# A change to a kernel

A Trainium2 kernel in Tile. Each change is traced through the code before it is run; then its result is given, and at the end why.

## The inputs

From the reference program:

~~~python
D_MODEL = 1024
BATCH = 1
SEQ = 512
DEPTH = 1
ROPE_THETA = 10000.0
EPS = 1e-6
Q_BLOCK = 128
MLA_HEADS = 4
MLA_Q_RANK = 256
MLA_KV_RANK = 256
MLA_NOPE_DIM = 128
MLA_ROPE_DIM = 64
MLA_V_DIM = 128
DIFF_HEADS = 4
DIFF_QK_DIM = 64
DIFF_V_DIM = 2 * DIFF_QK_DIM
MIX_WIDTH = MLA_HEADS * MLA_V_DIM + DIFF_HEADS * DIFF_V_DIM
IN_SPLITS = (MLA_Q_RANK, MLA_KV_RANK, MLA_ROPE_DIM,
             DIFF_HEADS * 2 * DIFF_QK_DIM, DIFF_HEADS * 2 * DIFF_QK_DIM, DIFF_HEADS * DIFF_V_DIM)
IN_COLS = sum(IN_SPLITS)
N_GROUPS = 4
EXPERTS_PER_GROUP = 8
N_EXPERTS = N_GROUPS * EXPERTS_PER_GROUP
TOP_K = 2
D_EXPERT = 512
MOE_BLOCK = 128
MEM_LEN = 256
HEAD_DIM = 64
N_HEADS = D_MODEL // HEAD_DIM
N_KV_GROUPS = 4
HEADS_PER_GROUP = N_HEADS // N_KV_GROUPS
CMP_BLOCK = 32
CMP_STRIDE = 16
SEL_BLOCK = 64
SEL_TOP_N = 16
WINDOW = 512
SEL_Q_CHUNK = 16
CONV_CH = D_MODEL
CONV_WIDTH = 31
X_HEADS = 4
X_HEAD_DIM = D_MODEL // X_HEADS
D_FF = int(math.ceil(8 * D_MODEL / 3 / 256)) * 256
def setup_inputs(seed=0):
    out = dict(first_inputs(seed))
    for name, value in second_inputs(seed + 1).items():
        if name != "x":
            out[name + "_2"] = value
    return out
def setup_inputs(seed=0):
    import zlib
    import numpy as np
    out = dict(_drawn_inputs(seed))
    spreads = {}
    factors = {'norm1_g': 8.0,
     'q_a_norm_g': 8.0,
     'kv_a_norm_g': 8.0,
     'lambda_q1': 8.0,
     'lambda_q2': 3.873,
     'subln_g': 8.0,
     'norm2_g': 3.931,
     'b_router_group': 6.704,
     'b_router_expert': 7.667,
     'norm_mix_g_2': 6.523,
     'conv_dw_b_2': 12.44,
     'conv_ln_g_2': 23.568,
     'conv_ln_b_2': 22.421,
     'cmp_pos_2': 3.44,
     'norm_x_g_2': 182.685,
     'norm_ffn_g_2': 11.589,
     'final_norm_g_2': 22.832}
    for name, (base, spread) in spreads.items():
        noise = np.random.default_rng([zlib.crc32(name.encode()), seed]).standard_normal(out[name].shape)
        drawn = base * np.exp(spread * noise) if base else spread * noise
        out[name] = __import__('jax').numpy.asarray(drawn.astype(out[name].dtype))
    for name, factor in factors.items():
        out[name] = (out[name] * factor).astype(out[name].dtype)
    return out
~~~

## The kernel

This version passes the check below. Parts that the changes do not touch are left out, as marked.

~~~python
import math
from contextlib import ExitStack
import numpy as np
import concourse.bass as bass
import concourse.tile as tile
from concourse import mybir
from concourse.bass import ds
from concourse._compat import with_exitstack
F32 = mybir.dt.float32
F32R = mybir.dt.float32r
I32 = mybir.dt.int32
AF = mybir.ActivationFunctionType
OP = mybir.AluOpType
AX = mybir.AxisListType
PSUM = bass.MemoryType.PSUM
S, D, P = 512, 1024, 128
# ... lines 17 to 41 left out
    before = (np.arange(P)[:, None] < np.arange(P)[None, :]).astype(f)
# ... lines 43 to 49 left out
        self.tc, self.nc, self.A, self.dbg = tc, tc.nc, A, dbg or {}
# ... lines 51 to 53 left out
    def uid(self, s):
        self.n += 1
        return f"{s}_{self.n}"
# ... lines 57 to 59 left out
def bcast(ap, n=P):
    return bass.AP(tensor=ap.tensor, offset=ap.offset, ap=[[0, n]] + [list(x) for x in ap.ap])
def tokmajor(ap):
    return ap.rearrange("(t p) d -> p t d", p=P)
def split_from(K, hi, lo, src, scale=1.0, bias=None):
    nc = K.nc
    if bias is None:
        nc.scalar.activation(hi, src, AF.Copy, scale=scale)
        nc.vector.scalar_tensor_tensor(lo, src, scale, hi.bitcast(F32), op0=OP.mult, op1=OP.subtract)
# ... lines 69 to 72 left out
def load_w(K, pool, src, c0, c1, eng=None, rawpool=None):
    nc = K.nc
    kt = src.shape[0] // P
# ... lines 76 to 80 left out
    (eng or nc.sync).dma_start(raw, src[:, c0:c1].rearrange("(k p) c -> p k c", p=P))
# ... lines 82 to 84 left out
    K.lo_eng.tensor_tensor(lo, raw, hi.bitcast(F32), op=OP.subtract)
    return hi, lo
def rms_rows(K, pool, xt, n, gain, out, eps_rows, add=None):
# ... lines 88 to 94 left out
    if add is not None:
        for j in range(2):
            c = slice(j * n // 2, (j + 1) * n // 2)
# ... lines 98 to 102 left out
def to_feature_major(K, psum, src, hh, hl, t):
    nc = K.nc
    for g in range(ND // 4):
        pt = psum.tile([P, 4, P], F32, tag="tr", name=K.uid("tr"))
        for j in range(4):
            nc.tensor.transpose(pt[:, j, :], src[:, (4 * g + j) * P:(4 * g + j + 1) * P], K.ident)
# ... lines 109 to 112 left out
class Modulation:
    def __init__(self, K, pool, wpool, cs, chunk):
        self.K, self.wpool, self.cs, self.chunk, self.k = K, wpool, cs, chunk, 0
# ... lines 116 to 119 left out
        K, k, c = self.K, self.k, self.chunk
# ... lines 121 to 124 left out
    def sums(self, psum, m, out):
        for j in range(4):
            pb = psum.tile([P, 512], F32, tag="mm", name=self.K.uid("modb"))
            self.K.nc.tensor.matmul(pb[:m], self.K.ones[:, :m], self.acc[:, j * 512:(j + 1) * 512], start=True, stop=True)
            out(j, pb[:m])
def rope_tile(K, wk, ps, src_ps, scale):
# ... lines 131 to 133 left out
    pr = ps.tile([P, 512], F32, tag="mm", name=K.uid("pr"))
    nc.tensor.matmul(pr, K.rot, x, start=True, stop=True)
    y = wk.tile([P, S], F32, tag="ry", name=K.uid("ry"))
    nc.vector.tensor_tensor(y, pr, K.sinT, op=OP.mult)
    nc.gpsimd.tensor_tensor(x, x, K.cosT, op=OP.mult)
    nc.vector.tensor_tensor(x, x, y, op=OP.add)
    return x
def stack_q(K, x, i, dst, scale=1.0):
    a = slice(64 * i, 64 * i + 64)
    b = slice(64 - 64 * i, 128 - 64 * i)
    K.nc.scalar.activation(dst[a], x[a], AF.Copy, scale=scale)
    K.nc.vector.scalar_tensor_tensor(dst[b], x[a], scale, dst[a].bitcast(F32), op0=OP.mult, op1=OP.subtract)
def stack_k(K, x, i, dh, dl):
    nc = K.nc
    a = slice(64 * i, 64 * i + 64)
    b = slice(64 - 64 * i, 128 - 64 * i)
# ... lines 150 to 153 left out
def project(K, ps, wh, wl, c, hh, hl, f0=0):
    kt = wh.shape[1]
    pz = ps.tile([P, 512], F32, tag="mm", name=K.uid("pz"))
    for k in range(kt):
        mm3(K.nc, pz, wh[:, k, c:c + P], wl[:, k, c:c + P], hh[:, f0 + k], hl[:, f0 + k], k == 0, k == kt - 1)
    return pz
def project_rows(K, out, hh, hl, t, wh, wl, f0=0, kt=ND):
    ts_ = slice(t * P, (t + 1) * P)
    for k in range(kt):
        mm3(K.nc, out, hh[:, f0 + k, ts_], hl[:, f0 + k, ts_], wh(k), wl(k), k == 0, k == kt - 1)
def softmax_rows(K, wk, pscore, mn, n=S):
# ... lines 165 to 170 left out
def transpose_rows(K, pst, p, PT, t, nb=NT):
# ... lines 172 to 175 left out
def phase_a1(K, pp, ps, pst, cs, dpool, modd):
    tc, nc, A = K.tc, K.nc, K.A
    T = {}
    w_in = A["w_in"][0]
    K.cosT = pp.tile([P, S], F32, name="cosT")
    K.sinT = pp.tile([P, S], F32, name="sinT")
    K.rot = pp.tile([P, P], F32, name="rot")
# ... lines 183 to 192 left out
    with tc.tile_pool(name="a_h", bufs=1) as ph, tc.tile_pool(name="a_w", bufs=2) as wp:
        hh = ph.tile([P, ND, S], F32R, name="hh")
        hl = ph.tile([P, ND, S], F32R, name="hl")
        with tc.tile_pool(name="a_norm", bufs=1, reuse_waits="tile") as pn:
# ... lines 197 to 200 left out
            def out1(j, pb):
                s = slice((j % 2) * 512, (j % 2 + 1) * 512)
# ... lines 203 to 220 left out
        with tc.tile_pool(name="a_proj", bufs=2, reuse_waits="tile") as wk:
# ... lines 222 to 242 left out
            for j in range(2):
                wh, wl = load_w(K, wp, w_in, 256 * j, 256 * j + 256)
                for t in range(NT):
                    pz = ps.tile([P, 512], F32, tag="mm", name=K.uid("pz"))
                    project_rows(K, pz[:, :256], hh, hl, t, lambda k: wh[:, k], lambda k: wl[:, k])
                    jk = wk.tile([P, 256], F32, tag="jk", name=K.uid("jk"))
                    nc.scalar.activation(jk, pz[:, :256], AF.Square, accum_out=ssq[:, j, t:t + 1])
                    nc.vector.tensor_copy(cqkv[:, t, 256 * j:256 * j + 256], pz[:, :256])
# ... lines 251 to 266 left out
            for j in range(2):
                mod_steps(2)
                wh, wl = load_w(K, wp, w_in, 1600 + 256 * j, 1856 + 256 * j)
                for t in range(NT):
                    pz = ps.tile([P, 512], F32, tag="mm", name=K.uid("pz"))
                    project_rows(K, pz[:, :256], hh, hl, t, lambda k: wh[:, k], lambda k: wl[:, k])
                    nc.vector.tensor_copy(dv[:, t, 256 * j:256 * j + 256], pz[:, :256])
# ... lines 274 to 288 left out
def phase_up(K, T, pa, ps):
    tc, nc, A = K.tc, K.nc, K.A
# ... lines 291 to 294 left out
    with tc.tile_pool(name="a_up", bufs=1, reuse_waits="tile") as pu:
# ... lines 296 to 313 left out
        for t in range(NT):
            pz = ps.tile([P, 512], F32, tag="mm", name=K.uid("pz"))
            pzv = pz.rearrange("p (h c) -> p h c", c=P)
# ... lines 317 to 329 left out
def phase_a2(K, T, mh, ml, ps, pst, lam, lam_init):
    tc, nc, A = K.tc, K.nc, K.A
    with tc.tile_pool(name="a_aw", bufs=2, reuse_waits="tile") as wk:
# ... lines 333 to 335 left out
        def diff_head(h):
            PT = wk.tile([P, NT, S], F32, tag="PT", name=K.uid("PT"))
            for t in range(NT):
                ts_ = slice(t * P, (t + 1) * P)
# ... lines 340 to 350 left out
            po = ps.tile([P, NT, P], F32, tag="mm", name=K.uid("po"))
            for t in range(NT):
                for j in range(NT):
                    nc.tensor.matmul(po[:, t, :], PT[:, j, t * P:(t + 1) * P], T["dv"][:, j, h * P:(h + 1) * P],
                                     start=(j == 0 and t == 0), stop=(j == NT - 1), skip_group_check=True)
# ... lines 356 to 367 left out
        def mla_head(h):
            qh, ql, kh, kl = T["qk"][h]
            PT = wk.tile([P, NT, S], F32, tag="PT", name=K.uid("PT"))
            for t in range(NT):
                ts_ = slice(t * P, (t + 1) * P)
# ... lines 373 to 380 left out
            po = ps.tile([P, 512], F32, tag="mm", name=K.uid("po"))
# ... lines 382 to 387 left out
def phase_a(K, R, mid, ctx, st_b, dpool, modd):
    tc, nc, A = K.tc, K.nc, K.A
    with ExitStack() as st:
        ps = st.enter_context(tc.tile_pool(name="a_ps", bufs=3, space=PSUM))
# ... lines 392 to 401 left out
        for j, n in enumerate(("lambda_q1", "lambda_k1", "lambda_q2", "lambda_k2")):
# ... lines 403 to 411 left out
        with ExitStack() as sm:
# ... lines 413 to 430 left out
            pc = sc.enter_context(tc.tile_pool(name="c_const", bufs=1, reuse_waits="tile"))
            C = a3_consts(K, pc, modd)
# ... lines 433 to 443 left out
def expert_slab(K, pool, e, j):
    src = K.A[("w_expert_gate", "w_expert_up", "w_expert_down")[j // 2]][0, e]
    n = src.shape[0] // 2
    sl = pool.tile([P, n // P, src.shape[1]], F32, tag="raw", name=K.uid("ew"))
    K.nc.sync.dma_start(sl, src[(j % 2) * n:(j % 2 + 1) * n].rearrange("(k p) c -> p k c", p=P))
# ... lines 449 to 452 left out
    nc, A = K.nc, K.A
# ... lines 454 to 466 left out
def phase_a3a(K, R, mh, ml, ps, modd):
    tc, nc, A = K.tc, K.nc, K.A
    X = R["X"]
    with tc.tile_pool(name="c_mix", bufs=1, reuse_waits="tile") as pm, \
# ... lines 471 to 475 left out
        for j in range(4):
            c = slice(256 * j, 256 * j + 256)
            wh, wl = load_w(K, wp, A["w_out"][0], 256 * j, 256 * j + 256, rawpool=R["ring"])
            for t in range(NT):
                pz = ps.tile([P, 512], F32, tag="mm", name=K.uid("pz"))
                project_rows(K, pz[:, :256], mh, ml, t, lambda k: wh[:, k], lambda k: wl[:, k])
                tmp = pm.tile([P, 256], F32, tag="res", bufs=2, name=K.uid("res"))
                nc.vector.tensor_tensor(tmp, pz[:, :256], gate1[:, c], op=OP.mult)
                nc.gpsimd.tensor_tensor(X[:, t, c], X[:, t, c], tmp, op=OP.add)
def phase_a3b(K, R, ps, pst, g2, sh2, wr, br):
    tc, nc, A = K.tc, K.nc, K.A
    X = R["X"]
    with tc.tile_pool(name="c_nrm", bufs=1, reuse_waits="tile") as pm:
        for t in range(NT):
# ... lines 490 to 502 left out
            pl = ps.tile([P, 512], F32, tag="mm", name=K.uid("pl"))
# ... lines 504 to 508 left out
def routing(K, R, pb, ps):
    tc, nc, A = K.tc, K.nc, K.A
    L = R["L"]
    v, gp = nc.vector, nc.gpsimd
    with tc.tile_pool(name="r_work", bufs=1, reuse_waits="tile") as w:
        it = w.tile([P, 32], F32, name="it32")
        gp.iota(it, pattern=[[1, 32]], base=0, channel_multiplier=0, allow_small_or_imprecise_dtypes=True)
        before = w.tile([P, P], F32, name="before")
# ... lines 517 to 563 left out
        pr = ps.tile([P, 512], F32, tag="mm", name=K.uid("rank"))
        first = True
        for t in range(NT + 1):
            o = pr[:, 32 * t:32 * t + 32]
            for u in range(t):
                nc.tensor.matmul(o, K.ones, oh[:, u], start=first, stop=(t == NT and u == NT - 1), skip_group_check=True)
                first = False
            if t < NT:
                nc.tensor.matmul(o, before, oh[:, t], start=first, stop=False, skip_group_check=True)
# ... lines 573 to 582 left out
        for j, (ohj, ij) in enumerate(((oh1, i1), (oh2, i2))):
# ... lines 584 to 608 left out
        for j in range(4):
            pt = ps.tile([P, 512], F32, tag="mm", name=K.uid("row"))
# ... lines 611 to 614 left out
def phase_b(K, R):
    tc, nc, A = K.tc, K.nc, K.A
    v, gp = nc.vector, nc.gpsimd
    with ExitStack() as st:
# ... lines 619 to 622 left out
        pmm = st.enter_context(tc.tile_pool(name="e_ps", bufs=4, space=PSUM))
        pst = st.enter_context(tc.tile_pool(name="e_pst", bufs=2, space=PSUM))
        pcb = st.enter_context(tc.tile_pool(name="e_pcb", bufs=2, space=PSUM))
# ... lines 626 to 633 left out
        def gather(base, n, xg):
            sl = wk.tile([P, 2, NT], F32, tag="sl", name=K.uid("sl"))
            if isinstance(base, int):
# ... lines 637 to 644 left out
            for f in range(0, ND, 2):
                px = pst.tile([P, 2, 256], F32, tag="tr", name=K.uid("px"))
                for j in range(2):
                    fs = slice((f + j) * P, (f + j + 1) * P)
                    for t in range(NT):
                        nc.tensor.matmul(px[:, j, :n], R["H2h"][:, t, fs], oh[:, t, :n],
                                         start=(t == 0 and j == 0), stop=False, skip_group_check=True)
                        nc.tensor.matmul(px[:, j, :n], R["H2l"][:, t, fs], oh[:, t, :n],
                                         start=False, stop=(t == NT - 1), skip_group_check=True)
# ... lines 654 to 667 left out
        def weights(e):
            if isinstance(e, int):
# ... lines 670 to 674 left out
            for name in ("w_expert_gate", "w_expert_up", "w_expert_down"):
                src = A[name][0, ds(e, 1)].rearrange("a k c -> (a k) c")
                c = src.shape[1]
                for j in range(0, src.shape[0] // P, 1024 // c):
                    sl = wk.tile([P, 1024 // c, c], F32, tag="ov", bufs=1, name=K.uid("ov"))
                    n = 1024 // c * P
                    nc.sync.dma_start(sl, src[j * P:j * P + n].rearrange("(k p) c -> p k c", p=P))
# ... lines 682 to 685 left out
        def ffn(xg, experts, ohT, ws):
# ... lines 687 to 690 left out
            for _ in range(2):
                pz = pmm.tile([P, 512], F32, tag="mm", name=K.uid("eg"))
                for k in range(ND):
                    for i in range(ne):
                        nc.tensor.matmul(pz[64 * i:64 * i + 64], xg[:, k, 64 * i:64 * i + 64], next(rows_[i]),
                                         start=(k == 0), stop=(k == ND - 1))
                pgu.append(pz)
# ... lines 698 to 701 left out
            times_sig2(K, sg[:n], pg[:n], sg[:n])
# ... lines 703 to 710 left out
            pys = [pmm.tile([P, 512], F32, tag="mm", name=K.uid("ey")) for c in range(2)]
# ... lines 712 to 718 left out
            for c in range(2):
                cs = slice(512 * c, 512 * c + 512)
# ... lines 721 to 724 left out
        def combine(parts):
            for t in range(NT):
                for c in range(2):
                    cs = slice(512 * c, 512 * c + 512)
                    pc = pcb.tile([P, 512], F32, tag="cb", name=K.uid("cb"))
                    for i, (ohT, yh, yl, n) in enumerate(parts):
                        o = ohT[:n, t * P:(t + 1) * P]
                        nc.tensor.matmul(pc, o, yh[:n, cs], start=(i == 0), stop=False)
                        nc.tensor.matmul(pc, o, yl[:n, cs], start=False, stop=(i == len(parts) - 1))
                    v.tensor_tensor(X[:, t, cs], X[:, t, cs], pc, op=OP.add)
        nov = nc.values_load(ti[0:1, NTAB:NTAB + 1], min_val=0, max_val=NTAB,
                             skip_runtime_bounds_check_because="a count of blocks made above")
        with tc.For_i(0, nov, 1) as i:
            o = wk.tile([P, 1], F32, tag="offi", bufs=1, name="offi")
            v.tensor_copy(o, off[:, ds(i, 1)])
            sp = wk.tile([P, 1], F32, tag="spi", bufs=1, name="spi")
            v.tensor_tensor(sp, itp[:, 0:1], o, op=OP.add)
            xg = wk.tile([P, ND, P], F32, tag="xg", bufs=3, name="xgo")
            gather(o, 64, [xg])
            ohT, ws = scatter_rows(sp, 64)
            e = nc.values_load(ti[0:1, ds(i, 1)], engines=(mybir.EngineType.SP,), min_val=0, max_val=NE - 1,
                               skip_runtime_bounds_check_because="clamped above")
            combine([ffn(xg, [e], ohT, ws)])
        for q in range(NE // 4):
            xg = [wk.tile([P, ND, P], F32, tag="xg", bufs=3, name=K.uid("xg")) for _ in range(2)]
            gather(256 * q, 256, xg)
            parts = []
            for pr in range(2):
                p0 = 2 * q + pr
                ohT, ws = scatter_rows(itp[:, p0:p0 + 1], P)
                parts.append(ffn(xg[pr], [2 * p0, 2 * p0 + 1], ohT, ws))
                if pr == 1 or p0 >= NE // 2 - 2:
                    combine(parts)
                    parts = []
def half_tanh(K, wk, src, tag="sig", n=S, **kw):
    e = wk.tile([P, n], F32, tag=tag, name=K.uid(tag), **kw)
    K.nc.scalar.activation(e, src, AF.Tanh, scale=0.5)
    return e
def times_sig2(K, out, x, t):
    K.nc.vector.scalar_tensor_tensor(out, t, 1.0, x, op0=OP.add, op1=OP.mult)
def norm_to_feature(K, pool, pst, X, gain, hh, hl, t):
    hn = pool.tile([P, D], F32, tag="hn", bufs=2, name=K.uid("hn"))
    rms_rows(K, pool, X[:, t, :], D, gain, hn, None)
    to_feature_major(K, pst, hn, hh, hl, t)
def two_norms(K, pool, pst, X, gain1, gain2, hh, hl):
    nc, v = K.nc, K.nc.vector
    g1 = pool.tile([P, D], F32, name="tn_g1")
    nc.sync.dma_start(g1, bcast(gain1))
    g2 = pool.tile([P, D], F32, name="tn_g2")
    nc.sync.dma_start(g2, bcast(gain2))
    for t in range(NT):
        x = X[:, t, :]
        xg = pool.tile([P, D], F32, tag="tn_x", bufs=2, name=K.uid("tnx"))
        junk = pool.tile([P, D], F32, tag="nrm_junk", name=K.uid("junk"))
        q = pool.tile([P, 4], F32, tag="tn_q", bufs=2, name=K.uid("tnq"))
        v.tensor_tensor(xg, x, g1, op=OP.mult)
        nc.scalar.activation(junk, x, AF.Square, accum_out=q[:, 0:1])
        nc.scalar.activation(junk, xg, AF.Square, accum_out=q[:, 1:2])
        v.tensor_scalar(q[:, 0:1], q[:, 0:1], 1.0 / D, EPS, op0=OP.mult, op1=OP.add)
        v.tensor_scalar(q[:, 1:2], q[:, 1:2], 1.0 / D, None, op0=OP.mult)
        v.scalar_tensor_tensor(q[:, 1:2], q[:, 0:1], EPS, q[:, 1:2], op0=OP.mult, op1=OP.add)
        nc.gpsimd.tensor_tensor(q[:, 2:4], q[:, 0:2], K.mhalf[:, 0:2], op=OP.pow)
        hn = pool.tile([P, D], F32, tag="hn", bufs=2, name=K.uid("hn"))
        v.scalar_tensor_tensor(hn, xg, q[:, 3:4], g2, op0=OP.mult, op1=OP.mult)
        to_feature_major(K, pst, hn, hh, hl, t)
        v.tensor_scalar(x, xg, q[:, 2:3], None, op0=OP.mult)
def rows_out(K, pool, ps, wp, src, hh, hl, X, kt=ND):
    for j in range(4):
        c = slice(256 * j, 256 * j + 256)
        wh, wl = load_w(K, wp, src, 256 * j, 256 * j + 256)
        for t in range(NT):
            pz = ps.tile([P, 512], F32, tag="mm", name=K.uid("pz"))
            project_rows(K, pz[:, :256], hh, hl, t, lambda k: wh[:, k], lambda k: wl[:, k])
            K.nc.vector.tensor_tensor(X[:, t, c], X[:, t, c], pz[:, :256], op=OP.add)
def bias_vectors(K, pool, dpool, ps):
    nc, A = K.nc, K.A
    rb = pool.tile([33, 16], F32, bufs=1, name="rb")
    nc.gpsimd.memset(rb[32:33, :], BIG)
    nc.gpsimd.dma_start(rb[0:32, :], A["rel_bias_2"])
    hot = pool.tile([33, 640], F32, bufs=1, name="hot")
    nc.gpsimd.dma_start(hot, A["k_hot"])
    vec = pool.tile([16, 640], F32, bufs=1, name="vec")
    for j in range(2):
        pv = ps.tile([P, 512], F32, tag="mm", name=K.uid("pv"))
        c = slice(320 * j, 320 * j + 320)
        nc.tensor.matmul(pv[:16, :320], rb, hot[:, c], start=True, stop=True)
        nc.vector.tensor_copy(vec[:, c], pv[:16, :320])
    d = dpool.tile([16, 640], F32, name="vecd")
    nc.gpsimd.dma_start(d, vec)
    rep = dpool.tile([16, P, 640], F32, name="vecrep")
# ... lines 815 to 854 stand in the diff
    w_in = A["w_in_2"][0]
    with ExitStack() as so, ExitStack() as st:
        ps = so.enter_context(tc.tile_pool(name="m_ps", bufs=3, space=PSUM))
        pst = so.enter_context(tc.tile_pool(name="m_pst", bufs=2, space=PSUM))
        psc = so.enter_context(tc.tile_pool(name="m_psc", bufs=2, space=PSUM))
        pso = so.enter_context(tc.tile_pool(name="m_pso", bufs=1, space=PSUM))
        ph = st.enter_context(tc.tile_pool(name="m_h", bufs=1, reuse_waits="tile"))
        hh = ph.tile([P, ND, S], F32R, name="hh2")
        hl = ph.tile([P, ND, S], F32R, name="hl2")
        nsa = ph.tile([P, ND, S], F32, name="nsa")
        cva = ph.tile([P, ND, S], F32, name="cva")
        cvp = ph.tile([P, ND, 34], F32, name="cvp")
        with tc.tile_pool(name="m_cv", bufs=1, reuse_waits="tile") as pcv:
            rows = pcv.tile([34, D], F32, name="cvrows")
            gp.dma_start(rows[0:31], A["conv_dw_w_2"][0])
            for j, n in enumerate(("conv_dw_b_2", "conv_ln_g_2", "conv_ln_b_2")):
                gp.dma_start(rows[31 + j:32 + j], A[n])
            pt = pst.tile([P, ND, 64], F32, tag="tr", name=K.uid("tr"))
            for c in range(ND):
                nc.tensor.transpose(pt[:, c, :34], rows[:, c * P:(c + 1) * P], K.ident[:34, :34])
            v.tensor_scalar(cvp[:, :, 0:31], pt[:, :, 0:31], 0.5, None, op0=OP.mult)
            v.tensor_copy(cvp[:, :, 31:32], pt[:, :, 31:32])
            v.tensor_scalar(cvp[:, :, 32:34], pt[:, :, 32:34], 0.5, None, op0=OP.mult)
        wp = st.enter_context(tc.tile_pool(name="m_w", bufs=2, reuse_waits="tile"))
        with tc.tile_pool(name="m_n", bufs=1, reuse_waits="tile") as pn:
            two_norms(K, pn, pst, X, A["final_norm_g"], A["norm_mix_g_2"][0], hh, hl)
        def proj(c0):
            wh, wl = load_w(K, wp, w_in, c0, c0 + P)
            return project(K, ps, wh, wl, 0, hh, hl)
        with ExitStack() as sk:
            kv = sk.enter_context(tc.tile_pool(name="m_kv", bufs=1, reuse_waits="tile"))
            kch = kv.tile([P, 4, 32], F32R, name="kch")
            kcl = kv.tile([P, 4, 32], F32R, name="kcl")
            vcz = kv.tile([P, 4, 4, 64], F32, name="vcz")
            gates = kv.tile([P, NT, 48], F32, name="gates")
            KS = [[None] * 4 for b in range(2)]
            V = [kv.tile([P, NT, 256], F32, name=f"V{b}") for b in range(2)]
            gp.memset(kch.bitcast(F32), 0.0)
            gp.memset(kcl.bitcast(F32), 0.0)
            gp.memset(vcz, 0.0)
            wq = sk.enter_context(tc.tile_pool(name="m_q", bufs=2, reuse_waits="tile"))
            def k_stacks(j):
                for b, c0 in ((0, 3584), (1, 4096)):
                    pz = proj(c0 + P * j)
                    for i in range(2):
                        KS[b][2 * j + i] = [kv.tile([P, S], F32R, tag=f"K{b}{i}{x}", name=K.uid("K")) for x in range(2)]
                        stack_k(K, pz, i, *KS[b][2 * j + i])
            def q_stacks(g):
                qs = []
                for j in range(2):
                    pz = proj(2048 + 256 * g + P * j)
                    for i in range(2):
                        q = wq.tile([P, S], F32R, tag=f"q{j}{i}", name=K.uid("q"))
                        stack_q(K, pz, i, q, -0.125)
                        qs.append(q)
                return qs
            for b, c0 in ((0, 3840), (1, 4352)):
                for j in range(2):
                    x = wq.tile([P, S], F32, tag="vT", bufs=1, name=K.uid("vT"))
                    nc.scalar.activation(x, proj(c0 + P * j), AF.Copy)
                    pt = pst.tile([P, NT, P], F32, tag="tr", name=K.uid("tr"))
                    for t in range(NT):
                        nc.tensor.transpose(pt[:, t, :], x[:, t * P:(t + 1) * P], K.ident)
                    v.tensor_copy(V[b][:, :, P * j:P * j + P], pt)
# ... lines 919 to 941 stand in the diff
                nc.scalar.activation(sg, proj(4608)[:48], AF.Tanh, scale=0.5)
                pt = pst.tile([P, NT, P], F32, tag="tr", name=K.uid("tr"))
                for t in range(NT):
                    nc.tensor.transpose(pt[:, t, :48], sg[:, t * P:(t + 1) * P], K.ident[:48, :48])
                v.tensor_scalar(gates, pt[:, :, :48], 0.5, 0.5, op0=OP.mult, op1=OP.add)
                gp.affine_select(gates[:, 0, 0:16], gates[:, 0, 0:16], pattern=[[0, 16]], compare_op=OP.is_ge,
                                 fill=0.0, base=-31, channel_multiplier=1)
            wk = sk.enter_context(tc.tile_pool(name="m_wk", bufs=2, reuse_waits="tile"))
            def conv_tile(c):
                e = half_tanh(K, wk, proj(1024 + P * c), tag="cve", bufs=1)
                yield
                cv = wk.tile([P, 30 + S], F32, tag="cv", name=K.uid("cv"))
                gp.memset(cv[:, :30], 0.0)
                times_sig2(K, cv[:, 30:], proj(P * c), e)
                yield
                acc = cva[:, c, :]
                v.tensor_scalar(acc, cv[:, 0:S], cvp[:, c, 0:1], cvp[:, c, 31:32], op0=OP.mult, op1=OP.add)
                for j in range(1, 31):
                    v.scalar_tensor_tensor(acc, cv[:, j:j + S], cvp[:, c, j:j + 1], acc, op0=OP.mult, op1=OP.add)
                    if j in TAPS:
                        yield
                yield
            def bias_tiles(g):
                bt = []
                bc = wk.tile([P, NT, 4, 32], F32, tag="bc", bufs=1, name=K.uid("bc"))
                gp.memset(bc, BIG)
                for r in range(4):
                    h = 4 * g + r
                    x = wk.tile([P, S], F32, tag=f"bias{r}", bufs=1, name=K.uid("bias"))
                    src = vecd[h, 0, 127:639]
                    nc.sync.dma_start(x, bass.AP(tensor=src.tensor, offset=src.offset, ap=[[639, P], [1, S]]))
                    for t in range(NT):
                        n = 7 + 8 * t
                        s0 = 415 - 128 * t
                        gp.tensor_copy(bc[:, t, r, :n], x[:, s0:s0 + 16 * (n - 1) + 1:16])
                    bt.append(x)
                return bt, bc
            def cmp_branch(g, qs, bc):
                pc = psc.tile([P, NT, 4, 32], F32, tag="sc", name=K.uid("pc"))
                first = True
                for t in range(NT):
                    for r in range(4):
                        q = qs[r][:, t * P:(t + 1) * P]
                        nc.tensor.matmul(pc[:, t, r, :], q, kch[:, g, :], start=first, stop=False, skip_group_check=True)
                        nc.tensor.matmul(pc[:, t, r, :], q, kcl[:, g, :], start=False, stop=True, skip_group_check=True)
                        first = False
                s = wk.tile([P, NT * 4, 32], F32, tag="cs", bufs=1, name=K.uid("cs"))
                sv = s.rearrange("p (t r) n -> p t r n", r=4)
                v.tensor_tensor(s, pc.rearrange("p t r n -> p (t r) n"), bc.rearrange("p t r n -> p (t r) n"), op=OP.add)
                m = wk.tile([P, 2, 16], F32, tag="cm", name=K.uid("cm"))
                v.tensor_reduce(m[:, 0], s, axis=AX.X, op=OP.min)
                v.tensor_tensor(s, s, m[:, 0, :, None].to_broadcast([P, 16, 32]), op=OP.subtract)
                nc.scalar.activation(s, s, AF.Exp, scale=-1.0)
                v.tensor_reduce(m[:, 1], s, axis=AX.X, op=OP.add)
                v.tensor_scalar(m[:, 1], m[:, 1], 1e-30, None, op0=OP.max)
                v.reciprocal(m[:, 1], m[:, 1])
                mg = m[:, 1].rearrange("p (t r) -> p t r", r=4)
                v.tensor_tensor(mg, mg, gates[:, :, 4 * g:4 * g + 4], op=OP.mult)
                v.tensor_tensor(s, s, m[:, 1, :, None].to_broadcast([P, 16, 32]), op=OP.mult)
                pt = pst.tile([P, NT, P], F32, tag="tr", name=K.uid("tr"))
                for t in range(NT):
                    nc.tensor.transpose(pt[:, t, :], s[:, 4 * t:4 * t + 4, :].rearrange("p a b -> p (a b)"), K.ident)
                x = wk.tile([P, S], F32, tag="cpT", name=K.uid("cpT"))
                nc.scalar.activation(x, pt.rearrange("p a b -> p (a b)"), AF.Copy)
                return x
            def attend(g, pr, qs, bt, cpT):
                po = pso.tile([P, S], F32, tag="po", name=K.uid("po"))
                for t in range(NT):
                    ts_ = slice(t * P, (t + 1) * P)
                    n = P * (t + 1)
                    b0 = 384 - P * t
                    probs = [wk.tile([P, 2, S], F32, tag=f"p{i}", name=K.uid("p")) for i in range(2)]
                    m = wk.tile([P, 2, 2, 2], F32, tag="am", name=K.uid("am"))
                    for b in range(2):
                        for i in range(2):
                            r = 2 * pr + i
                            sc = psc.tile([P, S], F32, tag="sc", name=K.uid("sc"))
                            nc.tensor.matmul(sc[:, :n], qs[r][:, ts_], KS[b][g][0][:, :n], start=True, stop=False)
                            nc.tensor.matmul(sc[:, :n], qs[r][:, ts_], KS[b][g][1][:, :n], start=False, stop=True)
                            p = probs[b][:, i, :n]
                            v.tensor_tensor_reduce(p, sc[:, :n], bt[r][:, b0:b0 + n], scale=1.0, scalar=3e38,
                                                   op0=OP.add, op1=OP.min, accum_out=m[:, 0, b, i:i + 1])
# ... lines 1024 to 1030 left out
                    for i in range(2):
                        r = 2 * pr + i
                        nc.tensor.matmul(po[64 * i:64 * i + 64, ts_], vcz[:, g, r, :], cpT[:, ts_], start=(t == 0),
                                         stop=False, skip_group_check=True)
                    for b in range(2):
# ... lines 1036 to 1045 left out
                        for k in range(t + 1):
                            for i in range(2):
                                nc.tensor.matmul(po[64 * i:64 * i + 64, ts_], V[b][:, k, 64 * g:64 * g + 64],
                                                 pts[i][:, k, :], start=False, stop=(b == 1 and k == t and t == NT - 1),
                                                 skip_group_check=True)
# ... lines 1051 to 1053 left out
            def gate_attention(c):
                ea = half_tanh(K, wk, proj(5680 + P * c), tag="ea", bufs=1)
                times_sig2(K, nsa[:, c], nsa[:, c], ea)
# ... lines 1057 to 1059 left out
            for u in range(ND):
# ... lines 1061 to 1067 left out
                for t, _ in enumerate(attend(g, pr, qs, bt, cpT)):
# ... lines 1069 to 1081 left out
        with tc.tile_pool(name="m_y", bufs=1, reuse_waits="tile") as py, \
# ... lines 1083 to 1085 left out
            total = ps.tile([P, 512], F32, tag="mm", name="ln_total")
# ... lines 1087 to 1105 left out
            for c in range(ND):
# ... lines 1107 to 1110 left out
                times_sig2(K, e, cva[:, c], e)
                nc.scalar.activation(sh[:, c], e, AF.Copy)
                v.tensor_tensor(sl[:, c], e, sh[:, c].bitcast(F32), op=OP.subtract)
            egs = [half_tanh(K, wk, proj(4656 + P * c), tag="eg", bufs=ND) for c in range(ND)]
            for c, eg in enumerate(egs):
                wh, wl = load_w(K, wp, A["conv_pw_w_2"][0], P * c, P * c + P)
                pz = project(K, ps, wh, wl, 0, sh, sl)
                times_sig2(K, eg, pz, eg)
# ... lines 1119 to 1123 left out
def cross(K, X):
    tc, nc, A = K.tc, K.nc, K.A
    v, gp = nc.vector, nc.gpsimd
    with ExitStack() as st:
        ps = st.enter_context(tc.tile_pool(name="x_ps", bufs=3, space=PSUM))
        pst = st.enter_context(tc.tile_pool(name="x_pst", bufs=2, space=PSUM))
        psc = st.enter_context(tc.tile_pool(name="x_psc", bufs=2, space=PSUM))
# ... lines 1131 to 1136 left out
        with tc.tile_pool(name="x_mem", bufs=1, reuse_waits="tile") as pe:
# ... lines 1138 to 1143 left out
            for j in range(4):
                wh, wl = load_w(K, wp, A["xkv_w_2"][0], 256 * j, 256 * j + 256)
                for i in range(2):
                    pz = ps.tile([P, 512], F32, tag="mm", name=K.uid("pz"))
                    for k in range(ND):
                        mm3(nc, pz[:, :256], wh[:, k, P * i:P * i + P], wl[:, k, P * i:P * i + P], mh[:, k], ml[:, k],
                            k == 0, k == ND - 1)
                    split_from(K, kh[:, 2 * j + i], kl[:, 2 * j + i], pz[:, :256])
            for j in range(4):
                wh, wl = load_w(K, wp, A["xkv_w_2"][0], 1024 + 256 * j, 1280 + 256 * j)
                for t in range(2):
                    pz = ps.tile([P, 512], F32, tag="mm", name=K.uid("pz"))
                    project_rows(K, pz[:, :256], mh, ml, t, lambda k: wh[:, k], lambda k: wl[:, k])
                    v.tensor_copy(vx[:, t, 256 * j:256 * j + 256], pz[:, :256])
# ... lines 1158 to 1170 left out
        with tc.tile_pool(name="x_o", bufs=1, reuse_waits="tile") as po_:
            oh = po_.tile([P, ND, S], F32R, name="xoh")
            ol = po_.tile([P, ND, S], F32R, name="xol")
            for h in range(4):
                PT = wk.tile([P, 2, S], F32, tag="xPT", name=K.uid("xPT"))
                for t in range(NT):
                    ts_ = slice(t * P, (t + 1) * P)
# ... lines 1178 to 1185 left out
                for i in range(2):
                    po = ps.tile([P, 512], F32, tag="mm", name=K.uid("po"))
# ... lines 1188 to 1192 left out
def ffn(K, X, out):
    tc, nc, A = K.tc, K.nc, K.A
    v, gp = nc.vector, nc.gpsimd
    NF = 22
    with ExitStack() as st:
        ps = st.enter_context(tc.tile_pool(name="f_ps", bufs=4, space=PSUM))
# ... lines 1199 to 1202 left out
        with tc.tile_pool(name="f_h", bufs=1, reuse_waits="tile") as ph, \
# ... lines 1204 to 1213 left out
            for m in range(NF):
# ... lines 1215 to 1220 left out
                times_sig2(K, s, pa, s)
# ... lines 1222 to 1224 left out
        with tc.tile_pool(name="f_w2", bufs=2, reuse_waits="tile") as wp, \
# ... lines 1226 to 1229 left out
            for c in range(2):
                cs = slice(512 * c, 512 * c + 512)
                pz = [ps.tile([P, 512], F32, tag="mm", name=K.uid("pz")) for t in range(NT)]
                for k0 in range(0, NF, 4):
                    kn = min(4, NF - k0)
                    wh, wl = load_w(K, wp, w[k0 * P:(k0 + kn) * P], 512 * c, 512 * c + 512)
                    for t in range(NT):
                        ts_ = slice(t * P, (t + 1) * P)
                        for k in range(kn):
                            mm3(nc, pz[t], gh[:, k0 + k, ts_], gl[:, k0 + k, ts_], wh[:, k], wl[:, k],
                                k0 + k == 0, k0 + k == NF - 1)
                for t in range(NT):
                    v.tensor_tensor(X[:, t, cs], X[:, t, cs], pz[t], op=OP.add)
# ... lines 1243 to 1247 left out
def tile_two_blocks(ctx: ExitStack, tc: tile.TileContext, A: dict, out, dbg=None, upto="z"):
    nc = tc.nc
    K = Core(ctx, tc, A, dbg)
    g = ctx.enter_context(tc.tile_pool(name="glob", bufs=1))
    K.ident = g.tile([P, P], F32, name="ident")
    nc.gpsimd.dma_start(K.ident, A["k_ident"])
    K.ones = g.tile([P, P], F32, name="ones")
    nc.gpsimd.memset(K.ones, 1.0)
    K.mhalf = g.tile([P, 16], F32, name="mhalf")
    nc.gpsimd.memset(K.mhalf, -0.5)
    R = {}
    dpool = ctx.enter_context(tc.tile_pool(name="dram", bufs=1, space=bass.MemoryType.DRAM))
# ... lines 1260 to 1274 left out
_INS = [
# ... lines 1276 to 1280 left out
    "conv_pw_w_2", "cmp_pos_2", "cmp_w1_2", "cmp_w2_2", "w_out_2", "norm_x_g_2", "xq_w_2", "xkv_w_2",
# ... lines 1282 to 1287 left out
    arrays, A = {}, {}
# ... lines 1289 to 1292 left out
        A[name] = nc.dram_tensor(f"in_{name}_dram", a.shape, mybir.dt.from_np(a.dtype), kind="ExternalInput").ap()
# ... lines 1294 to 1298 left out
~~~

## The check

Each version is built for the chip and then run in the instruction-level simulator with its race detector on. The run must end, and the outputs must be finite and agree with the reference within bounds. A version can fail by a data race, a semaphore race, a deadlock, NaN or inf, wrong values, a read of memory that it has not written, or a refusal by the build. The simulator fills memory that was never written with NaN and refuses most reads of bytes that still belong to an earlier tile. Tile gives a tile its slot at its first write; tiles of one tag take their slots in the order in which the code first writes them, while other ready work may be reordered; a deadlock over slots is found when the kernel is built.

## Change 1, to the kernel above

~~~diff
--- before.py
+++ after.py
@@ -815,40 +815,39 @@
     for h in range(16):
         nc.gpsimd.dma_start(rep[h], bcast(d[h]))
     return rep
-def compress(K, pool, ps, xT, i, wide):
+def compress_weights(K, pool, i):
     nc, A = K.nc, K.A
-    w1 = pool.tile([P, 32, P], F32, tag="cw1", name=K.uid("cw1"))
-    nc.gpsimd.memset(w1, 0.0)
-    pos = pool.tile([P, 32], F32, tag="cpos", name=K.uid("cpos"))
-    pr_ = pool.tile([32, P], F32, tag="cposr", name=K.uid("cposr"))
-    src = A["cmp_w1_2"][0, i].rearrange("l d e -> d l e")
+    w1 = pool.tile([P, 32, 64], F32, name=f"cw1{i}")
+    w2 = pool.tile([P, 64], F32, name=f"cw2{i}")
+    pr_ = pool.tile([32, P], F32, name=f"cposr{i}")
     for g in range(2):
         r = slice(64 * g, 64 * g + 64)
-        nc.gpsimd.dma_start(w1[r, :, r], src)
-        nc.gpsimd.dma_start(pr_[:, r], A["cmp_pos_2"][0, i])
+        nc.sync.dma_start(w1[r], A["cmp_w1_2"][0, i].rearrange("l d e -> d l e"))
+        nc.sync.dma_start(w2[r], A["cmp_w2_2"][0, i])
+        nc.sync.dma_start(pr_[:, r], A["cmp_pos_2"][0, i])
+    return w1, w2, pr_
+def compress(K, pool, ps, xT, w1, pr_):
+    nc = K.nc
+    pos = pool.tile([P, 32], F32, tag="cpos", name=K.uid("cpos"))
     pp = ps.tile([P, 512], F32, tag="mm", name=K.uid("pp"))
     nc.tensor.transpose(pp[:, :32], pr_, K.ident[:32, :32])
     nc.vector.tensor_copy(pos, pp[:, :32])
     win = pool.tile([P, 32, 2, 31], F32, tag="cwin", name=K.uid("cwin"))
-    xa = xT if isinstance(xT, bass.AP) else xT[:]
     for pr in range(2):
         base = xT[:, pr, :]
         wv = bass.AP(tensor=base.tensor, offset=base.offset, ap=[list(base.ap[0]), [1, 32], [16, 31]])
         nc.vector.tensor_tensor(win[:, :, pr, :], wv, pos[:, :, None].to_broadcast([P, 32, 31]), op=OP.add)
     pz = ps.tile([P, 512], F32, tag="mm", name=K.uid("cz"))
     for l in range(32):
-        nc.tensor.matmul(pz[:, :62], w1[:, l, :], win[:, l].rearrange("p a b -> p (a b)"), start=(l == 0), stop=(l == 31))
-    r = half_tanh(K, pool, pz[:, :62], tag="csig", n=62)
+        for g in range(2):
+            r = slice(64 * g, 64 * g + 64)
+            nc.tensor.matmul(pz[r, :62], w1[r, l, :], win[r, l].rearrange("p a b -> p (a b)"), start=(l == 0), stop=(l == 31))
+    t = half_tanh(K, pool, pz[:, :62], tag="csig", n=62)
     z = pool.tile([P, 2, 31], F32, tag="cz", name=K.uid("czs"))
     zf = z.rearrange("p a b -> p (a b)")
-    times_sig2(K, zf, pz[:, :62], r)
+    times_sig2(K, zf, pz[:, :62], t)
     nc.vector.tensor_scalar(zf, zf, 0.5, None, op0=OP.mult)
-    w2 = pool.tile([P, P], F32, tag="cw2", name=K.uid("cw2"))
-    nc.gpsimd.memset(w2, 0.0)
-    for g in range(2):
-        r = slice(64 * g, 64 * g + 64)
-        nc.gpsimd.dma_start(w2[r, r], A["cmp_w2_2"][0, i])
-    return z, w2
+    return z
 def mixer(K, X, vecd):
     tc, nc, A = K.tc, K.nc, K.A
     v, gp = nc.vector, nc.gpsimd
@@ -919,23 +918,29 @@
             k_stacks(0)
             q_next = q_stacks(0)
             with tc.tile_pool(name="m_c", bufs=1, reuse_waits="tile") as pc:
+                cw = [compress_weights(K, pc, i) for i in range(2)]
+                halves = [slice(0, 64), slice(64, 128)]
                 xT = pc.tile([P, 2, S], F32, tag="kcT", name="kcT")
                 for j in range(2):
                     nc.scalar.activation(xT[:, j], proj(3072 + P * j), AF.Copy)
-                z, w2 = compress(K, pc, ps, xT, 0, None)
+                w1, w2, pr_ = cw[0]
+                z = compress(K, pc, ps, xT, w1, pr_)
                 pk = ps.tile([P, 512], F32, tag="mm", name=K.uid("pk"))
-                nc.tensor.matmul(pk[:, :62], w2, z.rearrange("p a b -> p (a b)"), start=True, stop=True)
+                for r in halves:
+                    nc.tensor.matmul(pk[r, :62], w2[r], z[r].rearrange("p a b -> p (a b)"), start=True, stop=True)
                 for g in range(4):
                     i = g % 2
                     stack_k(K, pk[:, 31 * (g // 2):31 * (g // 2) + 31], i, kch[:, g, :31], kcl[:, g, :31])
                 xT = pc.tile([P, 2, S], F32, tag="kcT", name="vcT")
                 for j in range(2):
                     nc.scalar.activation(xT[:, j], proj(3328 + P * j), AF.Copy)
-                z, w2 = compress(K, pc, ps, xT, 1, None)
+                w1, w2, pr_ = cw[1]
+                z = compress(K, pc, ps, xT, w1, pr_)
                 pk = ps.tile([P, 512], F32, tag="mm", name=K.uid("pk"))
                 for j in range(2):
-                    nc.tensor.matmul(pk[:31, P * j:P * j + P], z[:, j, :], w2, start=(j == 0), stop=True,
-                                     skip_group_check=True)
+                    for r in halves:
+                        nc.tensor.matmul(pk[:31, P * j + r.start:P * j + r.stop], z[r, j, :], w2[r],
+                                         start=(j == 0 and r.start == 0), stop=True, skip_group_check=True)
                 for r in range(4):
                     v.tensor_copy(vcz[32 * r:32 * r + 31, :, r, :], pk[:31, :256].rearrange("p (g d) -> p g d", d=64))
                 sg = pc.tile([48, S], F32, name="sgT")
~~~

### Trace

1. The diff, hunk by hunk.
- Hunk 1a: new `compress_weights` loads `w1` as [128, 32, 64], `w2` as [128, 64] and `pr_` as [32, 128] on `nc.sync`, under the names `cw1{i}`, `cw2{i}`, `cposr{i}`. The block-diagonal layout and both `memset` calls go.
- Hunk 1b: the `cz` accumulation becomes two K=64, M=64 matmuls per `l`, into `pz[r, :62]`. The tanh tile is renamed `t`.
- Hunk 2a: both weight sets are loaded at the top of pool `m_c`.
- Hunk 2b: the first `pk` becomes two matmuls into `pk[r, :62]`.
- Hunk 2c: the second `pk` becomes four matmuls into `pk[:31, P*j + r.start : P*j + r.stop]`, with `start` only on the first.

2. Does the loss of the memsets leave unwritten bytes? `w1[r]` for g = 0 covers partitions 0-63 over all 32 × 64 elements, and g = 1 covers 64-127. `w2[r]` does the same over 64 columns. `pr_[:, r]` covers columns 0-63 and 64-127 on 32 partitions. The source shapes match the old slices `w1[r, :, r]` and `w2[r, r]`, namely [64, 32, 64] and [64, 64]. Every byte read is written by a DMA under its own name. The tiles are F32, and the reference draws are not printed; the constants that the kernel loads into F32 tiles on `nc.sync` elsewhere (`bcast(gain1)`) come from the same input set, and nothing printed asks for a cast. The `w1` DMA has runs of 64 elements, 2048 descriptors in all, far below 65,535 per engine.

3. Slots and space in `m_c` (bufs=1). The six weight tiles have distinct names, so none waits for another's release. Before: one `cw1` slot of 32 × 128 × 4 = 16384 bytes, `cw2` 512, `cposr` 512, together 17408. After: 2 × 8192 + 2 × 256 + 2 × 512 = 17920 bytes per partition. The growth is 512 bytes. The removed memsets carried waits of the weight DMAs on their own tiles.

4. The `cz` loop by hand.
- l = 0, g = 0: operands on partitions 0-63, out `pz[0:64, :62]`, start. This clears the bits of the bank on quadrants 0-1.
- l = 0, g = 1: operands on partitions 64-127, out `pz[64:128, :62]`, start. This clears quadrants 2-3.
- l = 15: both add. l = 31: both add and stop.

Does the second start erase the first group's bits? The Trainium skill, "PSUM — Partial Sum Buffer", limits the cleared region to the quadrants the matmul writes and calls groups in different quadrants of one bank independent. The bits survive. Row tiles 0 and 64 do share a bank here, but they write quadrants 0-1 and 2-3, and the collision that page measures is for one bank and one quadrant. Operand starts 0 and 64 are legal tile positions, with the row taken from the operands and the column from the output.

5. Values of `cz`. The old product with a block-diagonal `w1` gave out[64g + e] = sum over d of W[d, l, e] · win[64g + d]. The new matmul for half g computes exactly that sum. All 128 partitions of `pz[:, :62]` are written before `half_tanh` and `times_sig2` read them, and the rename from `r` to `t` keeps the slice variable away from `times_sig2`.

6. The first `pk`. `pk[0:64, :62]` comes from `w2[0:64]` and `z[0:64]`, and `pk[64:128, :62]` from the upper halves. Each is a one-matmul group with start and stop, in its own quadrants, so nothing accumulates and the values equal the old block-diagonal product. `stack_k` then reads columns 0-30 or 31-61 of half `i`, all written.

7. The second `pk`, bits and values. The tile is [128, 512] F32, one bank of 2048 bytes per partition.
- j = 0, r = 0:64: row tile 0, out partitions 0-30, columns 0-63, start.
- j = 0, r = 64:128: row tile 64, out partitions 0-30, columns 64-127, no start.
- j = 1, r = 0:64: row tile 0, columns 128-191.
- j = 1, r = 64:128: row tile 64, columns 192-255.

The first matmul clears the bits of quadrant 0 across the bank. The other three find clear bits on disjoint columns and overwrite. The old matmul gave column 64g + e = sum over d of z[64g + d] · W2[d, e], which the new ones reproduce. The copy into `vcz` reads `pk[:31, :256]`, fully written. The arithmetic is right.

8. The second `pk`, ordering. Are these four writes kept apart in time? All land in quadrant 0 of one bank, and neighbours alternate between row tile 0 and row tile 64. The page cited in step 4 warns that different row tiles may not access one bank at once, that software must synchronise them, and that two such writes into one bank and quadrant raise the collision error, at 64 columns well above its threshold of 4. The Trainium skill, "TensorE: Matmul & The Clock Gate", states that matmuls start and end in program order yet run concurrently when they sit in distinct row groups, a few nanoseconds apart. Program order therefore does not separate them. Tile gives two TensorE instructions queue order only, so no data dependency adds a semaphore. `skip_group_check=True` concerns the accumulation group and inserts no wait. Their inputs `z` and `w2` are all ready once the first matmul may start. The old code used K=128 matmuls of one row tile, which never met this. No line stands between j = 0, r = 0:64 and j = 0, r = 64:128.

9. Remaining places. The `ps` pool takes the same tiles in the same order under tag `mm` with three slots, so no new slot cycle arises. The six new `nc.sync` DMAs wait for space in `m_c`, freed by work issued earlier, and later `load_w` DMAs queue behind them without a cycle. The dropped `xa` was unused.

10. Weighing. Unwritten reads, space, bits and values all close. The certain fault is step 8: two row tiles write one bank and quadrant back to back with nothing ordering them, on every schedule. If the detector counts by bank alone, steps 4 and 6 would trip it earlier, in the same class. A refusal at build time for this pattern is possible, but no printed line shows such a check. The forecast is a PSUM bank conflict reported as a data race, at the latest in the second `pk` of `mixer`.

Verdict before the run: it fails with a data race (chance of passing: 24 in 100).

### Result

The version failed with a data race.

~~~text
PsumBankConflict: PSUM bank conflict (core 0): PE WRITE(pk_1200_7078) and the earlier PE WRITE(pk_1200_7078) both use PSUM bank 2, partitions 0-31, and nothing orders them: the earlier instruction is PE instruction #3714 and engine PE is only synchronized with PE instructions through #3713. PSUM collision: two Tensor Engine matmuls from different row tiles (stationary operands at SBUF partitions 0 and 64, tiling mode 64x32) write the same PSUM bank quadrant (partitions 0-30 and 0-30) without ordering. The PE array runs different row tiles of one tiling mode concurrently; on trn2 this is NRT error 1004 (PSUM_COLLISION) at 4 or more fp32 columns per matmul and silently wrong sums at 1-2 columns.
Prior Instruction I-7079 :  PE Matmult wait:S[DVE_49]>=864 out=[dt.float32@pk_1200_7078_set:[[512, 31], [1, 64]]] in=[dt.float32@cw21_6767_set:[[64, 64], [1, 64]], dt.float32@czs_1199_7075_set:[[62, 64], [1, 31]]] start_tensor_calc=True stop_tensor_calc=True tile_size=(64, 32) tile_position=(0, 0) 
Current Instruction I-7080 :  PE Matmult wait:S[DMAHW2_49]>=560 out=[dt.float32@pk_1200_7078_set+64:[[512, 31], [1, 64]]] in=[dt.float32@cw21_6767_set+4096:[[64, 64], [1, 64]], dt.float32@czs_1199_7075_set+3968:[[62, 64], [1, 31]]] start_tensor_calc=False stop_tensor_calc=True tile_size=(64, 32) tile_position=(64, 0) 
~~~

## Trying a fix

Step 8 found it: I-7079 is j = 0 on row tile 0 and I-7080 is j = 0 on row tile 64, both writing `pk` in bank 2, partitions 0-30. The halves need separate quadrants, as `pz[r, :62]` already gives them; one bank still suffices.

~~~diff
--- before.py
+++ after.py
@@ -940,8 +940,10 @@
                 for j in range(2):
                     for r in halves:
-                        nc.tensor.matmul(pk[:31, P * j + r.start:P * j + r.stop], z[r, j, :], w2[r],
-                                         start=(j == 0 and r.start == 0), stop=True, skip_group_check=True)
+                        nc.tensor.matmul(pk[r.start:r.start + 31, 64 * j:64 * j + 64], z[r, j, :], w2[r],
+                                         start=(j == 0), stop=True, skip_group_check=True)
                 for r in range(4):
-                    v.tensor_copy(vcz[32 * r:32 * r + 31, :, r, :], pk[:31, :256].rearrange("p (g d) -> p g d", d=64))
+                    for i in range(2):
+                        v.tensor_copy(vcz[32 * r:32 * r + 31, i:i + 3:2, r, :],
+                                      pk[64 * i:64 * i + 31, :128].rearrange("p (g d) -> p g d", d=64))
                 sg = pc.tile([48, S], F32, name="sgT")
                 nc.scalar.activation(sg, proj(4608)[:48], AF.Tanh, scale=0.5)
~~~

Row tile 0 now writes only quadrant 0 and row tile 64 only quadrant 2; each quadrant clears its bits once, at j = 0. Group 2 * j + i lands in `pk[64 * i:64 * i + 31]`, columns 64 * j onward, and the stepped copy returns it to that group of `vcz`. The slot count stays. The risks are the stepped destination and a later fault that the stop concealed; the `cz` loop already ran with the same quadrant split. Chance of passing: 89 in 100.

The patched version passed the check.

The pass confirms that the value-side product runs with row tile 0 in quadrant 0 and row tile 64 in quadrant 2, and that the stepped copy fills `vcz` correctly; the patched version was not run on a chip. It cures the fault and adds no wait between the two halves. The half-height matmuls stay; the price is eight copies into `vcz` instead of four. The new matmul outputs and the new copies were tested only together.

## Why change 1 failed

The deciding rule comes from the Trainium skill, "PSUM — Partial Sum Buffer": different row tiles of one tiling mode may not write one bank and quadrant unordered, and disjoint columns are no excuse. Before the change, the full-height operands `z[:, j, :]` and `w2` kept both matmuls in one row tile. A chip would be harmed too, by the collision error that this page reports; the failing version was not run on a chip.

The trace in hindsight. Step 8 decided it and named the reported pair. One statement there is false: "Their inputs `z` and `w2` are all ready once the first matmul may start." The two halves of `w2` come from separate DMAs, and I-7080 carries a DMA wait of its own. That wait gives no order against I-7079, so the finding stands.

The runs settle both doubts of step 10. The build did not refuse the kernel. The detector counts by quadrant: the `cz` loop and the first `pk` keep two row tiles in one bank, and the patched version passes with them. Step 2 rested on input dtypes that are not printed, and the pass bears it out. Step 9 miscounts: `compress_weights` issues three loads for each of two halves and is called twice, so there are twelve new `nc.sync` DMAs, not six; its conclusion does not depend on the count. The trace named no second fault, and the pass shows none.

To carry over. When a matmul is split into matmuls on different row tiles, as here with operands that start at partitions 0 and 64, check the output bank and quadrant of each: two row tiles of one tiling mode that write one bank and quadrant need separate quadrants, separate banks (as separate PSUM tiles give), operands on one row tile, or a wait or an explicit drain between them, even on disjoint columns.
